# A change to a kernel

A Trainium2 kernel in raw Bass. Each change is traced through the code before it is run; then its result is given, and at the end why.

## The inputs

From the reference program:

~~~python
D_MODEL = 1024
BATCH = 1
SEQ = 256
DEPTH = 1
CONV_WIDTH = 512
CONV_K = 3
N_HEADS = 8
HEAD_DIM = 64
V_DIM = 2 * HEAD_DIM
ATTN_QK = N_HEADS * 2 * HEAD_DIM
ATTN_V = N_HEADS * V_DIM
Q_BLOCK = 128
N_BUCKETS = 32
MAX_DISTANCE = 128
N_EXPERTS = 32
TOP_K = 4
D_EXPERT = D_MODEL
SWIGLU_ALPHA = 1.702
SWIGLU_LIMIT = 7.0
MOE_BLOCK = 256
D_IN = 3 * CONV_WIDTH + 2 * ATTN_QK + ATTN_V + 2 * D_MODEL
EPS = 1e-6
kernel_name = "hybrid_conv_diffattn_moe_adaln_block"
_drawn_inputs = setup_inputs
def setup_inputs(seed: int = 0) -> dict:
    key = jax.random.key(seed)
    ks = jax.random.split(key, 32)
    f32 = jnp.float32
    L = DEPTH
    def nrm(k, shape, scale):
        return jax.random.normal(k, shape, f32) * scale
    return {
        'x': nrm(ks[0], (BATCH, SEQ, D_MODEL), 1.0),
        'c': nrm(ks[1], (BATCH, D_MODEL), 1.0),
        'w_ada': nrm(ks[2], (L, D_MODEL, 6 * D_MODEL), 0.5 * D_MODEL ** -0.5),
        'b_ada': nrm(ks[3], (L, 6 * D_MODEL), 0.02),
        'norm1_g': 1.0 + nrm(ks[4], (L, D_MODEL), 0.02),
        'norm2_g': 1.0 + nrm(ks[5], (L, D_MODEL), 0.02),
        'w_in': nrm(ks[6], (L, D_MODEL, D_IN), D_MODEL ** -0.5),
        'conv_w': nrm(ks[7], (L, CONV_K, CONV_WIDTH), CONV_K ** -0.5),
        'conv_b': nrm(ks[8], (L, CONV_WIDTH), 0.02),
        'w_out_conv': nrm(ks[9], (L, CONV_WIDTH, D_MODEL), CONV_WIDTH ** -0.5),
        'lambda_q1': nrm(ks[10], (L, HEAD_DIM), 0.1),
        'lambda_k1': nrm(ks[11], (L, HEAD_DIM), 0.1),
        'lambda_q2': nrm(ks[12], (L, HEAD_DIM), 0.1),
        'lambda_k2': nrm(ks[13], (L, HEAD_DIM), 0.1),
        'subln_g': 1.0 + nrm(ks[14], (L, V_DIM), 0.02),
        'w_o_attn': nrm(ks[15], (L, ATTN_V, D_MODEL), ATTN_V ** -0.5),
        'w_merge': nrm(ks[16], (L, D_MODEL, D_MODEL), D_MODEL ** -0.5),
        'w_router': nrm(ks[17], (L, D_MODEL, N_EXPERTS), D_MODEL ** -0.5),
        'b_router': nrm(ks[18], (L, N_EXPERTS), 0.01),
        'w_gate_up': nrm(ks[19], (L, N_EXPERTS, D_MODEL, 2 * D_EXPERT), D_MODEL ** -0.5),
        'b_gate_up': nrm(ks[20], (L, N_EXPERTS, 2 * D_EXPERT), 0.02),
        'w_down': nrm(ks[21], (L, N_EXPERTS, D_EXPERT, D_MODEL), D_EXPERT ** -0.5),
        'b_down': nrm(ks[22], (L, N_EXPERTS, D_MODEL), 0.02),
        'rel_bias_table': nrm(ks[23], (N_BUCKETS, N_HEADS), 0.5),
        'normf_g': 1.0 + nrm(ks[24], (D_MODEL,), 0.02),
    }
def setup_inputs(seed=0):
    import zlib
    import numpy as np
    out = dict(_drawn_inputs(seed))
    spreads = {}
    factors = {'norm1_g': 4.313,
     'norm2_g': 27.712,
     'conv_b': 57.152,
     'lambda_q1': 200.0,
     'lambda_q2': 200.0,
     'subln_g': 179.748,
     'b_router': 56.64,
     'b_gate_up': 64.0,
     'b_down': 200.0,
     'normf_g': 24.77,
     'lambda_k2': 6.813,
     'rel_bias_table': 7.046}
    for name, (base, spread) in spreads.items():
        noise = np.random.default_rng([zlib.crc32(name.encode()), seed]).standard_normal(out[name].shape)
        drawn = base * np.exp(spread * noise) if base else spread * noise
        out[name] = __import__('jax').numpy.asarray(drawn.astype(out[name].dtype))
    for name, factor in factors.items():
        out[name] = (out[name] * factor).astype(out[name].dtype)
    return out
~~~

## The kernel

This version passes the check below. Parts that the changes do not touch are left out, as marked.

~~~python
import math
from contextlib import ExitStack
import numpy as np
import concourse.bass as bass
from concourse import mybir
F32 = mybir.dt.float32
F32R = mybir.dt.float32r
I32 = mybir.dt.int32
ALU = mybir.AluOpType
ACT = mybir.ActivationFunctionType
AX = mybir.AxisListType.X
P = 128
D = 1024
S = 256
KD = D // P
T = S // P
CONV = 512
KC = CONV // P
H = 8
HD = 64
VD = 2 * HD
NB = 32
MAX_DISTANCE = 128
E = 32
TOPK = 4
F = 1024
CAP = 64
# ... lines 28 to 30 left out
LAM_INIT = 0.8 - 0.6 * math.exp(-0.3 * 0)
MASKED = -3.0e38
TAKEN = 3.0e38
SLOT = 2048
# ... lines 35 to 37 left out
ROUNDS = -(-S // CAP)
CATCH_UP = 8
# ... lines 40 to 49 stand in the diff
             GA0: 4608, GA1: 5120, GB0: 5632, GB1: 6144}
CHUNKS = [(p, j) for j in range(2) for p in (Q0, K0, V0)]
# ... lines 52 to 54 left out
ADA_FROM = 3
STREAM = [("w", n) for n in range(ADA_FROM)]
# ... lines 57 to 61 left out
STAGE, WIDE, WIDE_UNTIL = 3, 5, 16
BUFFER, BEFORE, USES = {}, {}, {}
# ... lines 64 to 66 left out
for _n in range(len(STREAM)):
    _wide = _wide and not (STREAM[_n][0] == "w" and STREAM[_n][1] > WIDE_UNTIL)
    _b = min(range(WIDE if _wide else STAGE), key=lambda b: _last.get(b, -1))
    BEFORE[_n] = _last.get(_b)
# ... lines 71 to 77 stand in the diff
         13: [("att", 6)], 14: [("att", 7)], 15: [("att", 8)], 16: [("att", 9)], 17: [("att", 10)],
         19: [("modt", 0)], 20: [("modt", 1)], 21: [("modt", 2)], 22: [("modt", 3)]}
# ... lines 80 to 83 left out
        self.eng, self.sem, self.n, self.base = eng, sem, 0, None
    def value(self):
        return self.n if self.base is None else self.base + self.n
    def done(self, ins):
        self.n += 1
        return ins.then_inc(self.sem, 1)
    def wait(self):
        self.eng.wait_ge(self.sem, self.value())
def dap(ap, offset, dims):
    return bass.AP(tensor=ap.tensor, offset=ap.offset + offset, ap=dims)
# ... lines 94 to 98 left out
def block_kernel(nc, x, c, w_ada, b_ada, norm1_g, norm2_g, w_in, conv_w, conv_b, w_out_conv,
# ... lines 100 to 102 left out
    with ExitStack() as ctx:
# ... lines 104 to 112 left out
        def sem(name):
            return ctx.enter_context(nc.semaphore(name))
        x_sb = sb("x_sb", T * D)[:, :].rearrange("p (t n) -> p t n", t=T)
# ... lines 116 to 127 left out
        r_work = sb("r_work", 2756)
        r_cu = sb("r_cu", 1544)
        cst = sb("cst", NCONST)
# ... lines 131 to 138 left out
        stage = [at(f"stage{n}", o, SLOT) for n, o in enumerate([*o_stage, o_gate, o_gate + 8192])]
        w_hi = [at(f"w_hi{n}", o_w[2 * n], SLOT, F32R)[:, :].rearrange("p (k n) -> p k n", k=4) for n in range(2)]
        w_lo = [at(f"w_lo{n}", o_w[2 * n + 1], SLOT, F32R)[:, :].rearrange("p (k n) -> p k n", k=4) for n in range(2)]
        x_hi = at("x_hi", o_hh, 2048, F32R)[:, :].rearrange("p (k n) -> p k n", k=KD)
        x_lo = at("x_lo", o_hl, 2048, F32R)[:, :].rearrange("p (k n) -> p k n", k=KD)
# ... lines 144 to 148 left out
        r_bada = at("r_bada", o_bp, 2048)
        ada_first = [at(f"ada_first{n}", o, SLOT)
                     for n, o in enumerate([o_oh, o_ol, o_k, o_gb, o_bias, o_oh, o_ol, o_k])]
# ... lines 152 to 154 left out
        xn = r_xn[:, :].rearrange("p (t n) -> p t n", t=T)
        hT = r_ht[:, :].rearrange("p (k n) -> p k n", k=KD)
# ... lines 157 to 166 left out
        bias_t = r_bias[:, :].rearrange("p (h n) -> p h n", h=H)
# ... lines 168 to 174 stand in the diff
        hot = r_conv[0:NB, 128:512]
        g_sb = r_conv[0:H, 512:896]
        rows = r_conv[0:NVEC, 896:1024]
        cs32 = r_cu[:, 1288:1544].rearrange("p (k n) -> p k n", k=KD)
        lam_rows = r_conv[0:1, 1280:1536].rearrange("p (a n) -> p a n", a=4)
        table = r_conv[0:NB, 1536:1544]
        lam_s = r_conv[0:1, 1544:1552]
        csig = r_conv[:, 1552:1560]
# ... lines 183 to 196 left out
        aT = r_work[:, 2240:2752].rearrange("p (c n) -> p c n", c=4)
        ident = cst[:, C_ID:C_ID + 128]
        tri = cst[:, C_TRI:C_TRI + 128]
# ... lines 200 to 205 stand in the diff
            used_small[0] += n
            assert used_small[0] <= NSMALL
            return small[:, used_small[0] - n:used_small[0]]
        vecT = piece(NVEC)
        modT = piece(48)
        a1 = piece(KD)
        a2 = piece(KD)
        wr = piece(KD * E).rearrange("p (k n) -> p k n", k=KD)
        wra = piece(KD * E).rearrange("p (k n) -> p k n", k=KD)
        wsh = piece(E)
        brb = piece(E)
        stat = piece(8)
# ... lines 218 to 221 left out
        nlam = piece(1)
# ... lines 223 to 241 left out
        ps = ctx.enter_context(nc.psum_tensor("ps", [P, 8, 512], F32))
        scratch = nc.dram_tensor("bias_rows", (H, 384), F32, kind="Internal").ap()
        first_landed = [sem(f"first{n}_landed") for n in range(KD)]
        stage_landed = [sem(f"stage{n}_landed") for n in range(WIDE)]
        slot_landed = [sem(f"slot{n}_landed") for n in range(NSLOT + TWICE)]
# ... lines 247 to 253 stand in the diff
        c_ready, lam_landed, lam_exp, lam_ready, lam_out = (sem("c_ready"), sem("lam_landed"), sem("lam_exp"),
                                                          sem("lam_ready"), sem("lam_out"))
        csig_ready = sem("csig_ready")
        g_made, g_ready, bias_whole = sem("g_made"), sem("g_ready"), sem("bias_whole")
        sumsq, xn_ready, x_turned = sem("sumsq"), sem("xn_ready"), sem("x_turned")
        xT_act, xT_dve = sem("xT_act"), sem("xT_dve")
        mod_ready, mod_turned, modT_ready = sem("mod_ready"), sem("mod_turned"), sem("modT_ready")
        gate_rows, gates_ready, a1_ready = sem("gate_rows"), sem("gates_ready"), sem("a1_ready")
        half_done, hi_ready, lo_ready = sem("half_done"), sem("hi_ready"), sem("lo_ready")
        h_hi_ready, h_lo_ready, conv_hi, conv_lo = sem("h_hi_ready"), sem("h_lo_ready"), sem("conv_hi"), sem("conv_lo")
# ... lines 264 to 291 left out
        r_x_ready, r_o_ready, r_x1_ready, r_fin_ready = (
            sem("r_x_ready"), sem("r_o_ready"), sem("r_x1_ready"), sem("r_fin_ready"))
        dve_step, act_step, pool_step = sem("dve_step"), sem("act_step"), sem("pool_step")
        def slot(j, parity):
            return NSLOT + j if j < TWICE and parity else j
# ... lines 297 to 303 stand in the diff
        def wait_front_used(eng, what):
            if what[0] == "ada":
                eng.wait_ge(ada_used, KD * what[1] + what[2] + 1)
            else:
                eng.wait_ge(lo_ready, what[1] + 1)
        def wait_product(eng, p, h):
            eng.wait_ge(half_done, 2 * LAST_CHUNK[p] + h + 1)
        def panel_bank(p, h):
            return 2 * p + h if p in (Q0, K0, V0) else h
        def wait_evacuated(eng, p, h):
            eng.wait_ge(bank_free[h], p + 1)
# ... lines 315 to 325 stand in the diff
                w = {OC0: w_out_conv, OC1: w_out_conv, WO0: w_o_attn, WO1: w_o_attn, MG0: w_merge, MG1: w_merge}[p]
                w, col = w[0].rearrange("(k p) n -> p k n", p=P), 512 * (p in (OC1, WO1, MG1))
            return w[:, 4 * j:4 * j + 4, col:col + 512]
        block = ctx.enter_context(nc.Block())
        @block.sync
        def _(sp):
            def load_slot(j, e, parity):
                n = slot(j, parity)
                if j < UP_SLOTS:
                    sp.dma_start(expert[n][:, :], w_gate_up[0, e, P * j:P * j + P, :]).then_inc(slot_landed[n], 16)
                else:
                    d = (j - UP_SLOTS) * 2 * P
                    src = w_down[0, e, d:d + 2 * P, :].rearrange("(k p) n -> p k n", p=P)
                    sp.dma_start(expert[n][:, :].rearrange("p (k n) -> p k n", k=2), src).then_inc(slot_landed[n], 16)
# ... lines 340 to 380 stand in the diff
                    sp.wait_ge(conv_lo, 1)
                elif early == 4:
                    wait_product(sp, OC1, 1)
                elif early == 5:
                    wait_evacuated(sp, OC1, 1)
# ... lines 386 to 427 left out
        def _(pool):
            own = Steps(pool, pool_step)
            def root(dst, src, n, t=0):
                w = slice(t, t + src.shape[1])
                own.done(nc.gpsimd.tensor_scalar(padded[:, w], src, 1.0 / n, EPS, ALU.mult, ALU.add))
                own.wait()
                return nc.gpsimd.tensor_tensor(dst, padded[:, w], minus_half[:, w], ALU.pow)
            def root_of_halves(t):
                own.done(nc.gpsimd.tensor_tensor(stat[:, 4 + t:5 + t], stat[:, 4 + t:5 + t], stat[:, 6 + t:7 + t],
# ... lines 437 to 443 stand in the diff
            pool.wait_ge(bias_back, 16)
            nc.gpsimd.affine_select(out=bias_t, in_=bias_t, compare_op=ALU.is_ge, fill=MASKED, base=2 * P - 1,
                                    pattern=[[0, H], [-1, S]], channel_multiplier=-1).then_inc(bias_whole, 1)
# ... lines 447 to 460 left out
            for t in range(T):
                nc.gpsimd.tensor_copy(acc[:, t, :], x_sb[:, t, :]).then_inc(acc_started, 1)
# ... lines 463 to 465 left out
        @block.tensor
# ... lines 467 to 521 stand in the diff
                elif p in (WO0, WO1):
                    hi, lo = o_hi, o_lo
                    pe.wait_ge(oT_ready, H)
                else:
                    hi, lo = x_hi, x_lo
                    pe.wait_ge(m_lo, 2 * j + 2)
                pe.wait_ge(lo_ready, n + 1)
                wh, wl = w_hi[n % 2], w_lo[n % 2]
# ... lines 530 to 544 stand in the diff
                                 for k in range(4) for x_part, w_part in ((hi, wh), (hi, wl), (lo, wh))]
                        groups = [parts]
                    else:
                        groups = []
                        for blk in range(2):
                            col = (2 * h + blk) * P
                            groups.append([(ps[:, bank, blk * S:blk * S + S], w_part[:, k, col:col + P],
                                            x_part[:, 4 * j + k, :])
                                           for k in range(4) for w_part, x_part in ((wh, hi), (wh, lo), (wl, hi))])
                    for group in groups:
                        for i, (out_ap, lhs, rhs) in enumerate(group):
# ... lines 556 to 561 stand in the diff
                    half = n // 4
                    for p in (Q0, K0) if half == 0 else (Q1, K1):
# ... lines 564 to 594 left out
                if 3 <= n <= H + 2:
# ... lines 596 to 599 left out
                    for t in range(T):
                        mm = pe.transpose(ps[:, 7, t * P:t * P + P], o_n[:, t, :], ident)
# ... lines 602 to 616 stand in the diff
                    r = 32 * (g + half)
                    mm = pe.matmul(ps[:, 6 + half, :], ones[r:r + 1, :], mod[b][r:r + 1, :], start=True, stop=True)
# ... lines 619 to 635 left out
            for n in range(len(CHUNKS)):
# ... lines 637 to 646 stand in the diff
                    else:
                        mod_step(step)
                if n == ROUTER_BIAS:
                    pe.wait_ge(wra_ready, 1)
                    pe.wait_ge(gates_ready, 2)
                    pe.matmul(ps[:, 7, 0:E], ones, wsh, start=True, stop=True).then_inc(bias_r_done, 1)
# ... lines 653 to 770 left out
        def _(act):
# ... lines 772 to 779 left out
            for t in range(T):
                act.wait_ge(x_landed, 16 * T)
                act.activation(xn[:, t, :], x_sb[:, t, :], ACT.Square, accum_out=stat[:, t:t + 1]).then_inc(sumsq, 1)
            act.wait_ge(vec_ready, 1)
# ... lines 784 to 800 stand in the diff
            def split(n):
                wait_chunk(act, ("w", n))
                if n >= 2:
                    act.wait_ge(half_done, 2 * (n - 2) + 2)
                src = front_chunk(STREAM.index(("w", n)))[0][:, :].rearrange("p (k n) -> p k n", k=4)
                act.activation(w_hi[n % 2], src, ACT.Copy).then_inc(hi_ready, 1)
# ... lines 807 to 831 left out
            def attention(n):
# ... lines 833 to 845 left out
                if 2 <= n <= H + 1:
                    act.wait_ge(pv_done, n - 1)
                    for t in range(T):
                        ins = own.done(act.activation(junk[:, 0:P], ps[:, 5, t * P:t * P + P], ACT.Square,
                                                      accum_out=oss[:, t:t + 1]))
                        own.wait()
                    act.activation(junk[:, P:P + 1], junk[:, 0:1], ACT.Copy).then_inc(osq_done, 1)
                if 3 <= n <= H + 2:
                    act.wait_ge(o_turned, n - 2)
# ... lines 855 to 875 stand in the diff
                    act.dma_start(bias_t, dap(scratch, 0, [[1, P], [384, H], [1, S]])).then_inc(bias_back, 16)
                for kind, step in AFTER.get(n, []):
# ... lines 878 to 931 left out
            for n, (half, t, bank) in enumerate(LAST_PARTS):
# ... lines 933 to 935 left out
                act.activation(junk2, acc[:, t, 512 * half:512 * half + 512], ACT.Square,
                               accum_out=stat[:, 4 + 2 * half + t:5 + 2 * half + t]).then_inc(fin_sumsq, 1)
        @block.vector
        def _(v):
            own = Steps(v, dve_step)
            def normalise(dst, src, r):
# ... lines 942 to 1003 stand in the diff
                src = front_chunk(STREAM.index(("w", n)))[0][:, :].rearrange("p (k n) -> p k n", k=4)
                v.tensor_tensor(w_lo[n % 2], src, w_hi[n % 2], ALU.subtract).then_inc(lo_ready, 1)
            def attention(n, between):
# ... lines 1007 to 1028 left out
                if n < H:
# ... lines 1030 to 1045 left out
                    ins.then_inc(attn_ready, 1)
                if 2 <= n <= H + 1:
# ... lines 1048 to 1050 left out
                    for t in range(T):
                        ins = normalise(o_n[:, t, :], ps[:, 5, t * P:t * P + P], ors[:, t:t + 1])
# ... lines 1053 to 1065 stand in the diff
                v.wait_ge(wr_landed, 32)
                own.done(v.tensor_tensor(wra, wr, modT[:, M_SH2:M_SH2 + KD].unsqueeze(2).broadcast_to([P, KD, E]),
                                         ALU.mult))
                own.wait()
                own.done(v.tensor_reduce(wsh, wra.rearrange("p k n -> p n k"), AX, ALU.add))
                own.wait()
# ... lines 1072 to 1105 left out
            def merged_lo(q):
                v.wait_ge(m_hi, q + 1)
                v.tensor_tensor(x_lo[:, 2 * q:2 * q + 2, :], mT[:, 2 * q:2 * q + 2, :], x_hi[:, 2 * q:2 * q + 2, :],
                                ALU.subtract).then_inc(m_lo, 1)
            def residual(half, t):
# ... lines 1111 to 1113 left out
                wait_product(v, p, t)
# ... lines 1115 to 1135 stand in the diff
                        conv_u(h)
                    elif p in (OC0, OC1):
# ... lines 1138 to 1140 left out
                    elif p == MG0:
                        residual(0, h)
# ... lines 1143 to 1152 stand in the diff
                if ends and p in (WO0, WO1):
# ... lines 1154 to 1333 left out
def constants():
    cst = np.zeros((P, NDRAM), np.float32)
    cst[:, C_ID:C_ID + P] = np.eye(P)
    cst[:, C_TRI:C_TRI + P] = np.triu(np.ones((P, P)), 1)
    cst[:, C_ONE:C_ONE + P] = 1.0
    cst[:, C_IOTA:C_IOTA + CAP] = 1 + np.arange(CAP)
# ... lines 1340 to 1345 stand in the diff
    return cst, hot
_INS = ["x", "c", "w_ada", "b_ada", "norm1_g", "norm2_g", "w_in", "conv_w", "conv_b", "w_out_conv",
# ... lines 1348 to 1353 left out
    cst, hot = constants()
# ... lines 1355 to 1363 left out
~~~

## The check

Each version is built for the chip and then run in the instruction-level simulator with its race detector on. The run must end, and the outputs must be finite and agree with the reference within bounds. A version can fail by a data race, a semaphore race, a deadlock, NaN or inf, wrong values, a read of memory that it has not written, or a refusal by the build. The simulator fills memory that was never written with NaN and refuses most reads of bytes that still belong to an earlier tile. The race detector takes semaphore waits and drains, with what follows from them, as order. Queue order serves between TensorE's matmuls and transposes, except in the row-tile case below; on another engine it does not order a compute instruction's write after an earlier compute instruction's read, whatever the distance. It also counts as data races, when nothing orders them, two engines on one PSUM bank and 32-partition quadrant, reads included; two matmuls from different row tiles of one tiling mode into one bank and quadrant; and two Pool instructions in which different Q7 cores both read or both write the same 16 partitions, the cores being counted from each operand's start partition. A wait on an engine's compute instruction covers its earlier compute instructions. Most reads of SBUF or PSUM bytes last written under another tensor's name are refused, padding included.

## Change 1, to the kernel above

~~~diff
--- before.py
+++ after.py
@@ -40,10 +40,11 @@
 LAST_PARTS = [(0, 0, 4), (1, 0, 5), (0, 1, 2), (1, 1, 7)]
 V_G1, V_G2, V_CB, V_CW, V_SUB, V_C = 0, 8, 16, 20, 32, 33
 NVEC = 41
+K_OF = [slice(0, 2), slice(2, 4), slice(4, 8)]
 M_SH1, M_SC1, M_SH2, M_SC2 = 0, 8, 24, 32
-C_ID, C_TRI, C_ONE, C_IOTA, C_THR, C_PAIR, C_QUAD = 0, 128, 256, 384, 448, 452, 454
-NCONST = 454
-NDRAM = 454 + 32
+C_ID, C_TRI, C_ONE, C_IOTA, C_THR, C_PAIR, C_FOUR, C_QUAD = 0, 128, 256, 384, 448, 452, 454, 455
+NCONST = 455
+NDRAM = 455 + 32
 NSMALL = 1300
 Q0, K0, V0, Q1, K1, V1, CB, CC, CU, GA0, GA1, GB0, GB1, OC0, OC1, WO0, WO1, MG0, MG1 = range(19)
 PANEL_COL = {CB: 0, CC: 512, CU: 1024, Q0: 1536, Q1: 2048, K0: 2560, K1: 3072, V0: 3584, V1: 4096,
@@ -71,7 +72,7 @@
     _last[_b] = _n
     _uses[_b] += 1
     BUFFER[_n], USES[_n] = _b, _uses[_b]
-BIAS_AFTER = 1
+BIAS_AFTER = 2
 STAGE_ORDER = sorted(range(STAGE), key=lambda b: _last[b])
 STAGE_LAST = [STREAM[_last[b]][1] for b in STAGE_ORDER]
 AFTER = {7: [("att", 0)], 8: [("att", 1)], 9: [("att", 2)], 10: [("att", 3)], 11: [("att", 4)], 12: [("att", 5)],
@@ -168,7 +169,8 @@
         ga = r_gate[:, 0:2048].rearrange("p (k n) -> p k n", k=KD)
         gb = r_gate[:, 2048:4096].rearrange("p (k n) -> p k n", k=KD)
         bada = r_bada[:, :].rearrange("p (b n) -> p b n", b=4)
-        mod = [bada[:, b, :] for b in range(4)]
+        mod_q = [r_work[:, 512 * q:512 * q + 512] for q in range(2)]
+        mod = [*mod_q, *(bada[:, b, :] for b in range(1, 4))]
         bT = r_conv[:, 0:1024].rearrange("p (k n) -> p k n", k=KC)
         cT = r_conv[:, 1024:2048].rearrange("p (k n) -> p k n", k=KC)
         cu = r_cu[:, 0:1032].rearrange("p (k n) -> p k n", k=KC)
@@ -200,6 +202,7 @@
         ones = cst[:, C_ONE:C_ONE + 128]
         iota = cst[:, C_IOTA:C_IOTA + CAP]
         pair_sum = cst[:, C_PAIR:C_PAIR + 2]
+        four_sum = cst[:, C_FOUR:C_FOUR + 1]
         thr = cst[:, C_THR:C_THR + ROUNDS - 1]
         used_small = [0]
         def piece(n):
@@ -247,7 +250,7 @@
         ada_used, up_used, down_used = sem("ada_used"), sem("up_used"), sem("down_used")
         x_landed, rows_landed, ada_b_landed = sem("x_landed"), sem("rows_landed"), sem("ada_b_landed")
         ada_rest_landed = sem("ada_rest_landed")
-        bada_cleared = sem("bada_cleared")
+        ada_h_landed, bada_cleared = sem("ada_h_landed"), sem("bada_cleared")
         bias_in, bias_out, bias_back = sem("bias_in"), sem("bias_out"), sem("bias_back")
         wr_landed, late_landed, nf_landed = sem("wr_landed"), sem("late_landed"), sem("nf_landed")
         vec_turned, vec_ready = sem("vec_turned"), sem("vec_ready")
@@ -297,7 +300,8 @@
         def wait_slot(eng, j, m, parity):
             eng.wait_ge(slot_landed[slot(j, parity)], 16 * m + 16 if j < TWICE else 16 * (2 * m + parity) + 16)
         def front_chunk(n):
-            return stage[BUFFER[n]], stage_landed[BUFFER[n]], 16 * USES[n]
+            halves = BUFFER[n] in (BUFFER[0], BUFFER[1])
+            return stage[BUFFER[n]], stage_landed[BUFFER[n]], 16 * USES[n] + 16 * halves
         def wait_chunk(eng, what):
             _, landed, value = front_chunk(STREAM.index(what))
             eng.wait_ge(landed, value)
@@ -315,11 +319,14 @@
         win = w_in[0].rearrange("(k p) n -> p k n", p=P)
         x_dram = x[0].rearrange("(t p) n -> t p n", p=P)
         out_dram = out[0].rearrange("(t p) n -> t p n", p=P)
-        def front_source(what):
+        def front_source(what, half=0):
             if what[0] == "ada":
                 _, b, k = what
                 return w_ada[0, P * k:P * k + P, SLOT * b:SLOT * b + SLOT]
             p, j = CHUNKS[what[1]]
+            if what[1] < 2:
+                first = win[:, 2 * what[1] + half, PANEL_COL[Q0]:PANEL_COL[Q0] + 512]
+                return dap(first, 0, [list(first.ap[0]), [PANEL_COL[K0] - PANEL_COL[Q0], 2], [1, 512]])
             if p in PANEL_COL:
                 w, col = win, PANEL_COL[p]
             else:
@@ -340,41 +347,62 @@
             for t in range(T):
                 sp.dma_start(x_sb[:, t, :], x_dram[t]).then_inc(x_landed, 16)
             sp.dma_start(cst[:, :], consts[:, 0:NCONST]).then_inc(rows_landed, 16)
-            def ada_half(half):
+            def ada_quarter(q):
+                for c in range(2):
+                    n = 2 * q + c
+                    for j in range(4):
+                        row = P * (4 * c + j)
+                        src = w_ada[0, row:row + P, 0:SLOT].rearrange("p (g q n) -> p g q n", g=2, q=4)[:, :, q, :]
+                        dst = ada_first[n][:, 512 * j:512 * j + 512].rearrange("p (g n) -> p g n", g=2)
+                        sp.dma_start(dst, src).then_inc(first_landed[n], 16)
+                    if n == 0:
+                        sp.wait_ge(bada_cleared, 2)
+                        for qq in range(2):
+                            sp.dma_start(mod_q[qq][0:1, :].rearrange("p (g n) -> p g n", g=2),
+                                         dap(b_ada, 256 * qq, [[0, 1], [1024, 2], [1, 256]])).then_inc(ada_b_landed, 16)
+                    if n == 1:
+                        for i, v in enumerate((lambda_q1, lambda_k1, lambda_q2, lambda_k2)):
+                            sp.dma_start(lam_rows[:, i, :], v).then_inc(lam_landed, 16)
+            def ada_half():
                 for c in range(4):
-                    n = 4 * half + c
+                    n = 4 + c
                     if n >= 5:
                         sp.wait_ge(ada_used, n - 4)
                     for j in range(2):
                         row = P * (2 * c + j)
-                        src = w_ada[0, row:row + P, 0:SLOT].rearrange("p (g h n) -> p g h n", g=2, h=2)[:, :, half, :]
+                        src = w_ada[0, row:row + P, 0:SLOT].rearrange("p (g h n) -> p g h n", g=2, h=2)[:, :, 1, :]
                         dst = ada_first[n][:, 1024 * j:1024 * j + 1024].rearrange("p (g n) -> p g n", g=2)
                         sp.dma_start(dst, src).then_inc(first_landed[n], 16)
-                    if n == 0:
-                        for i, v in enumerate((lambda_q1, lambda_k1, lambda_q2, lambda_k2)):
-                            sp.dma_start(lam_rows[:, i, :], v).then_inc(lam_landed, 16)
-                        sp.dma_start(table, rel_bias_table).then_inc(bias_in, 16)
-                        sp.dma_start(hot, buckets).then_inc(bias_in, 16)
-                    if n == 1:
-                        sp.wait_ge(bada_cleared, 1)
+                    if n == 4:
                         for g in range(2):
-                            sp.dma_start(bada[32 * g:32 * g + 32, 0:2, :],
-                                         dap(b_ada, 1024 * g, [[0, 32], [512, 2], [1, 512]])).then_inc(ada_b_landed, 16)
-            ada_half(0)
+                            sp.dma_start(bada[32 * g:32 * g + 1, 1, :],
+                                         dap(b_ada, 1024 * g + 512, [[0, 1], [1, 512]])).then_inc(ada_h_landed, 16)
+            ada_quarter(0)
             for n, what in enumerate(STREAM):
+                if what == ("w", 1):
+                    ada_quarter(1)
+                    sp.dma_start(table, rel_bias_table).then_inc(bias_in, 16)
+                    sp.dma_start(hot, buckets).then_inc(bias_in, 16)
                 if what == ("w", 3):
-                    ada_half(1)
+                    ada_half()
                 buf, landed, _ = front_chunk(n)
                 if BEFORE[n] is not None:
                     wait_front_used(sp, STREAM[BEFORE[n]])
-                dst = buf[:, :] if what[0] == "ada" else buf[:, :].rearrange("p (k n) -> p k n", k=4)
-                sp.dma_start(dst, front_source(what)).then_inc(landed, 16)
+                if what[0] == "ada":
+                    dst = buf[:, :]
+                elif what[1] < 2:
+                    dst = buf[:, 1024:2048].rearrange("p (q n) -> p q n", q=2)
+                    sp.dma_start(buf[:, 0:1024].rearrange("p (q n) -> p q n", q=2),
+                                 front_source(what)).then_inc(landed, 16)
+                else:
+                    dst = buf[:, :].rearrange("p (k n) -> p k n", k=4)
+                sp.dma_start(dst, front_source(what, 1)).then_inc(landed, 16)
                 early = EARLY.get(what[1]) if what[0] == "w" else None
                 if early == 0:
                     sp.wait_ge(x_turned, 1)
                 elif early == 1:
-                    sp.wait_ge(h_hi_ready, 2)
-                    sp.wait_ge(h_lo_ready, 2)
+                    sp.wait_ge(h_hi_ready, 4)
+                    sp.wait_ge(h_lo_ready, 3)
                 elif early == 2:
                     sp.wait_ge(scores_read, H)
                 elif early == 3:
@@ -437,7 +465,8 @@
                                                  ALU.add))
                 own.wait()
                 return root(stat[:, 2 + t:3 + t], stat[:, 4 + t:5 + t], D, t)
-            nc.gpsimd.memset(r_bada[:, 0:1024], 0.0).then_inc(bada_cleared, 1)
+            nc.gpsimd.memset(r_work[:, 0:1024], 0.0).then_inc(bada_cleared, 1)
+            nc.gpsimd.memset(r_bada[:, 512:2048], 0.0).then_inc(bada_cleared, 1)
             own.done(nc.gpsimd.memset(minus_half, -0.5))
             pool.wait_ge(sumsq, 2)
             root(stat[:, 2:4], stat[:, 0:2], D).then_inc(r_x_ready, 1)
@@ -467,55 +496,96 @@
         def _(pe):
             pe.wait_ge(rows_landed, 16 * 7)
             pe.transpose(ps[:, 7, 0:NVEC], rows, ident[0:NVEC, 0:NVEC]).then_inc(vec_turned, 1)
-            pe.wait_ge(bias_in, 32)
-            pe.matmul(ps[0:H, 6, 0:384], table, hot, start=True, stop=True).then_inc(g_made, 1)
-            for t in range(T):
-                pe.wait_ge(xn_ready, t + 1)
-                for k in range(KD):
-                    m = pe.transpose(ps[:, 2 + k // 2, (k % 2) * S + t * P:(k % 2) * S + t * P + P],
-                                     xn[:, t, k * P:k * P + P], ident)
-            m.then_inc(x_turned, 1)
-            pe.wait_ge(lam_out, 1)
-            pe.wait_ge(vec_ready, 1)
-            pe.matmul(ps[:, 7, 0:1], ones[0:1, :], lam_s[:, 4:5], start=True, stop=True).then_inc(lam_ready, 1)
+            def turn_x():
+                for t in range(T):
+                    pe.wait_ge(xn_ready, t + 1)
+                    for k in range(KD):
+                        m = pe.transpose(ps[:, 2 + k // 2, (k % 2) * S + t * P:(k % 2) * S + t * P + P],
+                                         xn[:, t, k * P:k * P + P], ident)
+                m.then_inc(x_turned, 1)
+            def bias_rows():
+                pe.wait_ge(bias_in, 32)
+                pe.wait_ge(modT_ready, 2)
+                pe.matmul(ps[0:H, 7, 128:512], table, hot, start=True, stop=True).then_inc(g_made, 1)
+            def lam_column():
+                pe.wait_ge(lam_out, 1)
+                pe.matmul(ps[:, 7, 16:17], ones[0:1, :], lam_s[:, 4:5], start=True, stop=True).then_inc(lam_ready, 1)
             def ada_chunk(b, k):
                 if k == 0:
-                    pe.wait_ge(mod_ready, b + 1)
+                    pe.wait_ge(mod_ready, b + 2)
                 wait_chunk(pe, ("ada", b, k))
                 buf = front_chunk(STREAM.index(("ada", b, k)))[0]
                 for g in range(4):
                     m = pe.matmul(ps[32 * g:32 * g + 32, 6, :], cs32[:, k, :], buf[:, 512 * g:512 * g + 512],
                                   start=(k == 0), stop=(k == KD - 1))
                 m.then_inc(ada_used, 1)
-            def ada_first_chunk(half, c):
-                if c == 0 and half == 0:
+            def ada_quarter_chunk(q, c):
+                if c == 0 and q == 0:
                     pe.wait_ge(c_ready, 1)
-                    pe.wait_ge(g_ready, 1)
                 elif c == 0:
                     pe.wait_ge(mod_ready, 1)
-                pe.wait_ge(first_landed[4 * half + c], 32)
+                pe.wait_ge(first_landed[2 * q + c], 64)
+                for r in range(4):
+                    m = pe.matmul(ps[32 * r:32 * r + 32, 6, :], cs32[:, 4 * c + r, :],
+                                  ada_first[2 * q + c][:, 512 * r:512 * r + 512], start=(c == 0), stop=(c == 1))
+                m.then_inc(ada_used, 1)
+            def ada_half_chunk(c):
+                if c == 0:
+                    pe.wait_ge(mod_ready, 2)
+                pe.wait_ge(first_landed[4 + c], 32)
                 for r in range(4):
                     m = pe.matmul(ps[32 * r:32 * r + 32, 6, :], cs32[:, 2 * c + r // 2, :],
-                                  ada_first[4 * half + c][:, 512 * r:512 * r + 512], start=(c == 0), stop=(c == 3))
+                                  ada_first[4 + c][:, 512 * r:512 * r + 512], start=(c == 0), stop=(c == 3))
                 m.then_inc(ada_used, 1)
             def mod_turn(b):
                 for j in range(4):
                     row = mod[b][:, j * P:j * P + P]
                     if b < 2:
+                        m = pe.matmul(ps[:, 7, j:j + 1], row, four_sum, start=True, stop=True)
+                    elif b == 2:
                         m = pe.matmul(ps[:, 7, 2 * j:2 * j + 2], row, pair_sum, start=True, stop=True)
                     else:
                         m = pe.transpose(ps[:, 7, j * P:j * P + P], row, ident)
                 m.then_inc(mod_turned, 1)
-            for c in range(4):
-                ada_first_chunk(0, c)
+            ada_quarter_chunk(0, 0)
+            turn_x()
+            ada_quarter_chunk(0, 1)
+            pe.wait_ge(vec_ready, 1)
             pe.wait_ge(mod_ready, 1)
-            pe.wait_ge(lam_ready, 2)
             mod_turn(0)
+            def product_pass(n, step):
+                if step == 0:
+                    pe.wait_ge(h_hi_ready, (1, 2, 2, 4)[n])
+                    pe.wait_ge(hi_ready, n + 1)
+                    if n < 2:
+                        pe.wait_ge(xT_act, 2)
+                        pe.wait_ge(xT_dve, 2)
+                elif step == 1:
+                    pe.wait_ge(h_lo_ready, min(n, 2) + 1)
+                else:
+                    pe.wait_ge(lo_ready, n + 1)
+                w_part = (w_hi, w_hi, w_lo)[step][n % 2]
+                x_part = (x_hi, x_lo, x_hi)[step]
+                for q in range(2):
+                    for blk in range(2 if n == 3 else 4):
+                        for k in range(4 if n == 3 else 2):
+                            if n == 3:
+                                bank, side, col = q, blk, (2 * q + blk) * P
+                                w_slice, x_slice = w_part[:, k, col:col + P], x_part[:, 4 + k, :]
+                            else:
+                                bank, side, col = 2 * q + blk // 2, blk % 2, blk * P
+                                w_slice, x_slice = w_part[:, 2 * k + q, col:col + P], x_part[:, 2 * n + k, :]
+                            m = pe.matmul(ps[:, bank, side * S:side * S + S], w_slice, x_slice,
+                                          start=(n == 0 and step == 0 and side == 0 and k == 0),
+                                          stop=(n == 3 and step == 2 and side == 1 and k == 3),
+                                          skip_group_check=True)
+                    if step == 2:
+                        m.then_inc(half_done, 1)
             def product(n):
                 p, j = CHUNKS[n]
                 if p in PANEL_COL:
                     hi, lo = x_hi, x_lo
-                    pe.wait_ge(h_lo_ready, 1 if n < 3 else 2)
+                    pe.wait_ge(h_lo_ready, 2 if n < 3 else 3)
                 elif p in (OC0, OC1):
                     hi, lo = b_hi, b_lo
                     pe.wait_ge(conv_lo, 1)
@@ -530,15 +600,13 @@
                 ends = n == LAST_CHUNK[p]
                 for h in range(2):
                     bank = panel_bank(p, h)
-                    if n in (1, 2):
+                    if n == 2:
                         pe.wait_ge(xT_act, 2)
                         pe.wait_ge(xT_dve, 2)
                     elif j == 0 and p > Q0:
                         wait_evacuated(pe, Q0 if p == Q1 else p - 1, h)
                     if n == 2 and h == 1:
-                        pe.wait_ge(mod_ready, 2)
-                        pe.wait_ge(modT_ready, 1)
-                        mod_turn(1)
+                        ada_half_chunk(3)
                     if p in (V0, V1, MG0, MG1):
                         toks = slice(h * P, h * P + P)
                         parts = [(ps[:, bank, :], x_part[:, 4 * j + k, toks], w_part[:, k, :])
@@ -556,6 +624,10 @@
                             first = group is groups[0] and j == 0 and i == 0
                             last = group is groups[-1] and ends and i == len(group) - 1
                             m = pe.matmul(out_ap, lhs, rhs, start=first, stop=last, skip_group_check=True)
+                            if n == 2 and h == 1 and i == 5:
+                                pe.wait_ge(mod_ready, 3)
+                                pe.wait_ge(lam_ready, 2)
+                                mod_turn(2)
                     m.then_inc(half_done, 1)
             def attention(n):
                 if n < H:
@@ -602,15 +674,15 @@
                     mm.then_inc(o_turned, 1)
             def mod_step(n):
                 if n < 2:
-                    pe.wait_ge(mod_ready, n + 3)
+                    pe.wait_ge(mod_ready, n + 4)
                     pe.wait_ge(oT_ready, H)
-                    pe.wait_ge(modT_ready, n + 2)
-                    mod_turn(n + 2)
+                    pe.wait_ge(modT_ready, n + 3)
+                    mod_turn(n + 3)
                     return
-                b, g = (2, 0) if n == 2 else (3, 2)
-                pe.wait_ge(mod_ready, 4)
+                b, g = (3, 0) if n == 2 else (4, 2)
+                pe.wait_ge(mod_ready, 5)
                 if n == 2:
-                    pe.wait_ge(modT_ready, 4)
+                    pe.wait_ge(modT_ready, 5)
                 else:
                     pe.wait_ge(gates_ready, 1)
                 for half in range(2):
@@ -637,10 +709,25 @@
                 what = STREAM.index(("w", n)) + 1
                 if what < len(STREAM) and STREAM[what][0] == "ada":
                     ada_chunk(*STREAM[what][1:])
-                if n in (1, 2):
-                    ada_first_chunk(1, 2 * n - 2)
-                    ada_first_chunk(1, 2 * n - 1)
-                product(n)
+                if n == 2:
+                    bias_rows()
+                    lam_column()
+                    for c in range(3):
+                        ada_half_chunk(c)
+                if n == 0:
+                    product_pass(0, 0)
+                    ada_quarter_chunk(1, 0)
+                    ada_quarter_chunk(1, 1)
+                    product_pass(0, 1)
+                    pe.wait_ge(mod_ready, 2)
+                    pe.wait_ge(modT_ready, 1)
+                    mod_turn(1)
+                    product_pass(0, 2)
+                elif n in (1, 3):
+                    for step in range(3):
+                        product_pass(n, step)
+                else:
+                    product(n)
                 for kind, step in AFTER.get(n, []):
                     if kind == "att":
                         attention(step)
@@ -784,17 +871,15 @@
             act.activation(csig, vecT[:, V_C:V_C + KD], ACT.Sigmoid).then_inc(csig_ready, 1)
             act.wait_ge(lam_exp, 1)
             act.activation(lam_s[:, 2:4], lam_s[:, 0:2], ACT.Exp).then_inc(lam_exp, 1)
-            act.wait_ge(g_ready, 1)
-            act.dma_start(scratch, g_sb).then_inc(bias_out, 16)
             act.wait_ge(x_turned, 1)
             for b in (1, 3):
                 act.activation(hT[:, 2 * b:2 * b + 2, :], ps[:, 2 + b, :].rearrange("p (k n) -> p k n", k=2),
                                ACT.Copy).then_inc(xT_act, 1)
-            def h_parts(half):
-                act.wait_ge(a1_ready, half + 1)
+            def h_parts():
+                act.wait_ge(a1_ready, 3)
                 act.wait_ge(xT_act, 2)
                 act.wait_ge(xT_dve, 2)
-                for k in range(4 * half, 4 * half + 4):
+                for k in (6, 7):
                     ins = act.activation(x_hi[:, k, :], hT[:, k, :], ACT.Identity, scale=a1[:, k:k + 1],
                                          bias=modT[:, M_SH1 + k:M_SH1 + k + 1])
                 ins.then_inc(h_hi_ready, 1)
@@ -855,21 +940,26 @@
                     act.activation(o_hi[:, n - 3, :].rearrange("p (t n) -> p t n", t=T), backward(ps[:, 7, 0:S], T),
                                    ACT.Copy, scale=sub[:, 0:1]).then_inc(oT_hi, 1)
             split(0)
-            h_parts(0)
             split(1)
-            for g in range(4):
-                act.dma_start(bada[32 * g:32 * g + 32, 2:4, :],
-                              dap(b_ada, SLOT + 512 * g, [[0, 32], [SLOT, 2], [1, 512]])).then_inc(ada_rest_landed, 16)
-            act.dma_start(wr, w_router[0].rearrange("(k p) n -> p k n", p=P)).then_inc(wr_landed, 16)
-            act.dma_start(brb, dap(b_router, 0, [[0, P], [1, E]])).then_inc(wr_landed, 16)
             for n, (p, j) in enumerate(CHUNKS):
+                if n == 1:
+                    act.wait_ge(g_ready, 1)
+                    act.dma_start(scratch, g_sb).then_inc(bias_out, 16)
                 if n == LAST_CHUNK[p]:
                     for h in range(2):
                         evacuate(p, h)
                 if n + 2 < len(CHUNKS):
                     split(n + 2)
                 if n == 1:
-                    h_parts(1)
+                    h_parts()
+                if n == 3:
+                    for g in range(4):
+                        act.dma_start(bada[32 * g:32 * g + 1, 2:4, :],
+                                      dap(b_ada, SLOT + 512 * g,
+                                          [[0, 1], [SLOT, 2], [1, 512]])).then_inc(ada_rest_landed, 16)
+                if n == 5:
+                    act.dma_start(wr, w_router[0].rearrange("(k p) n -> p k n", p=P)).then_inc(wr_landed, 16)
+                    act.dma_start(brb, dap(b_router, 0, [[0, P], [1, E]])).then_inc(wr_landed, 16)
                 if n == BIAS_AFTER:
                     act.wait_ge(bias_out, 16)
                     act.wait_ge(ada_used, 5)
@@ -942,62 +1032,70 @@
                 return v.tensor_scalar(dst, src, r, None, ALU.mult)
             v.wait_ge(vec_turned, 1)
             v.tensor_copy(vecT, ps[:, 7, 0:NVEC]).then_inc(vec_ready, 1)
+            v.wait_ge(csig_ready, 1)
+            own.done(v.tensor_tensor(csig, csig, vecT[:, V_C:V_C + KD], ALU.mult))
+            own.wait()
+            v.tensor_copy(cs32, csig.unsqueeze(2).broadcast_to([P, KD, 32])).then_inc(c_ready, 1)
+            v.wait_ge(r_x_ready, 1)
+            for t in range(T):
+                normalise(xn[:, t, :], x_sb[:, t, :], stat[:, 2 + t:3 + t]).then_inc(xn_ready, 1)
             v.wait_ge(lam_landed, 64)
             lam = lam_rows.rearrange("p (a b) n -> p a b n", b=2)
             own.done(v.tensor_tensor(lam[:, :, 0, :], lam[:, :, 0, :], lam[:, :, 1, :], ALU.mult))
             own.wait()
             v.tensor_reduce(lam_s[:, 0:2], lam[:, :, 0, :], AX, ALU.add).then_inc(lam_exp, 1)
-            v.wait_ge(g_made, 1)
-            v.tensor_copy(g_sb, ps[0:H, 6, 0:384]).then_inc(g_ready, 1)
-            v.wait_ge(csig_ready, 1)
-            own.done(v.tensor_tensor(csig, csig, vecT[:, V_C:V_C + KD], ALU.mult))
-            own.wait()
-            v.tensor_copy(cs32, csig.unsqueeze(2).broadcast_to([P, KD, 32])).then_inc(c_ready, 1)
-            v.wait_ge(r_x_ready, 1)
-            for t in range(T):
-                normalise(xn[:, t, :], x_sb[:, t, :], stat[:, 2 + t:3 + t]).then_inc(xn_ready, 1)
-            v.wait_ge(lam_exp, 2)
-            own.done(v.tensor_tensor(lam_s[:, 4:5], lam_s[:, 3:4], lam_s[:, 2:3], ALU.subtract))
-            own.wait()
-            v.tensor_scalar(lam_s[:, 4:5], lam_s[:, 4:5], -LAM_INIT, None, ALU.add).then_inc(lam_out, 1)
-            v.wait_ge(lam_ready, 1)
-            v.tensor_copy(nlam, ps[:, 7, 0:1]).then_inc(lam_ready, 1)
             v.tensor_scalar(sub, vecT[:, V_SUB:V_SUB + 1], 1.0 - LAM_INIT, None, ALU.mult)
             v.wait_ge(x_turned, 1)
             for b in (0, 2):
                 v.tensor_copy(hT[:, 2 * b:2 * b + 2, :],
                               ps[:, 2 + b, :].rearrange("p (k n) -> p k n", k=2)).then_inc(xT_dve, 1)
+            v.wait_ge(lam_exp, 2)
+            own.done(v.tensor_tensor(lam_s[:, 4:5], lam_s[:, 3:4], lam_s[:, 2:3], ALU.subtract))
+            own.wait()
+            v.tensor_scalar(lam_s[:, 4:5], lam_s[:, 4:5], -LAM_INIT, None, ALU.add).then_inc(lam_out, 1)
+            def bias_and_lam():
+                v.wait_ge(g_made, 1)
+                v.wait_ge(lam_ready, 1)
+                v.tensor_copy(g_sb, ps[0:H, 7, 128:512]).then_inc(g_ready, 1)
+                v.tensor_copy(nlam, ps[:, 7, 16:17]).then_inc(lam_ready, 1)
             def mod_rows(b):
-                v.wait_ge(ada_used, 4 * (b + 1) if b < 2 else KD * b)
-                v.wait_ge(ada_b_landed, 32)
-                if b >= 2:
+                v.wait_ge(ada_used, (2, 4, KD, 2 * KD, 3 * KD)[b])
+                v.wait_ge(ada_b_landed if b < 2 else ada_h_landed, 32)
+                if b >= 3:
                     v.wait_ge(ada_rest_landed, 64)
-                v.tensor_tensor(mod[b], ps[:, 6, :], bada[:, b, :], ALU.add).then_inc(mod_ready, 1)
+                v.tensor_tensor(mod[b], ps[:, 6, :], mod[b], ALU.add).then_inc(mod_ready, 1)
             def mod_cols(b):
                 v.wait_ge(mod_turned, b + 1)
                 if b < 2:
-                    dst = modT[:, 0:16].rearrange("p (g h j) -> p g h j", g=2, h=2)[:, :, b, :]
+                    dst = modT[:, 0:16].rearrange("p (g q j) -> p g q j", g=2, q=4)[:, :, b, :]
+                    src = ps[:, 7, 0:4].rearrange("p (g j) -> p g j", g=2)
+                elif b == 2:
+                    dst = modT[:, 0:16].rearrange("p (g h j) -> p g h j", g=2, h=2)[:, :, 1, :]
                     src = ps[:, 7, 0:8].rearrange("p (j g) -> p g j", g=2)
                 else:
-                    dst = modT[:, 16 * (b - 1):16 * b].rearrange("p (g j) -> p g j", g=4)
+                    dst = modT[:, 16 * (b - 2):16 * (b - 1)].rearrange("p (g j) -> p g j", g=4)
                     src = ps[:, 7, :].rearrange("p (j g r) -> p g j r", j=4, r=32)[:, :, :, 0]
                 v.tensor_copy(dst, src).then_inc(modT_ready, 1)
-            def scale1(half):
-                v.wait_ge(modT_ready, half + 1)
-                ks = slice(4 * half, 4 * half + 4)
-                v.scalar_tensor_tensor(out=a1[:, ks], in0=modT[:, M_SC1 + 4 * half:M_SC1 + 4 * half + 4], scalar=1.0,
-                                       in1=vecT[:, V_G1 + 4 * half:V_G1 + 4 * half + 4],
+            def scale1(b):
+                v.wait_ge(modT_ready, b + 1)
+                ks = K_OF[b]
+                v.scalar_tensor_tensor(out=a1[:, ks], in0=modT[:, M_SC1 + ks.start:M_SC1 + ks.stop], scalar=1.0,
+                                       in1=vecT[:, V_G1 + ks.start:V_G1 + ks.stop],
                                        op0=ALU.add, op1=ALU.mult).then_inc(a1_ready, 1)
-                v.wait_ge(a1_ready, half + 1)
-            def h_parts(half):
+                v.wait_ge(a1_ready, b + 1)
+            def h_parts(b):
+                ks = K_OF[b]
                 v.wait_ge(xT_act, 2)
                 v.wait_ge(xT_dve, 2)
-                for k in range(4 * half, 4 * half + 4):
+                for k in range(ks.start, ks.start + 2):
+                    ins = v.tensor_scalar(x_hi[:, k, :], hT[:, k, :], a1[:, k:k + 1],
+                                          modT[:, M_SH1 + k:M_SH1 + k + 1], ALU.mult, ALU.add)
+                ins.then_inc(h_hi_ready, 1)
+                for k in range(ks.start, ks.stop):
                     own.done(v.tensor_scalar(h_sb[:, k, :], hT[:, k, :], a1[:, k:k + 1],
                                              modT[:, M_SH1 + k:M_SH1 + k + 1], ALU.mult, ALU.add))
                 own.wait()
-                v.wait_ge(h_hi_ready, half + 1)
-                ks = slice(4 * half, 4 * half + 4)
+                v.wait_ge(h_hi_ready, b + 1 if b < 2 else 4)
                 v.tensor_tensor(x_lo[:, ks, :], h_sb[:, ks, :], x_hi[:, ks, :], ALU.subtract).then_inc(h_lo_ready, 1)
             def split(n):
                 v.wait_ge(hi_ready, n + 1)
@@ -1053,13 +1151,13 @@
                     ins.then_inc(o_ready, 1)
             def mod_step(n):
                 if n < 2:
-                    mod_cols(n + 2)
+                    mod_cols(n + 3)
                     return
                 v.wait_ge(gate_rows, n - 1)
                 v.tensor_copy((g1b if n == 2 else g2b).rearrange("p (b n) -> p b n", b=2),
                               ps[:, 6:8, :]).then_inc(gates_ready, 1)
             def router_weights():
-                v.wait_ge(modT_ready, 4)
+                v.wait_ge(modT_ready, 5)
                 own.done(v.scalar_tensor_tensor(out=a2, in0=modT[:, M_SC2:M_SC2 + KD], scalar=1.0,
                                                 in1=vecT[:, V_G2:V_G2 + KD], op0=ALU.add, op1=ALU.mult))
                 own.wait()
@@ -1115,21 +1213,25 @@
                 v.tensor_tensor(tmp, ps[:, t, :], g1b[:, cols], ALU.mult).then_inc(bank_free[t], 1)
                 wait_evacuated(v, p, t)
                 v.tensor_tensor(x_sb[:, t, cols], x_sb[:, t, cols], tmp, ALU.add).then_inc(x1_ready, 1)
-            mod_rows(0)
-            mod_cols(0)
-            scale1(0)
-            split(0)
-            h_parts(0)
-            split(1)
+            for b in range(2):
+                mod_rows(b)
+                mod_cols(b)
+                scale1(b)
+                h_parts(b)
+                split(b)
             for n, (p, j) in enumerate(CHUNKS):
                 if n == 1:
-                    mod_rows(1)
+                    bias_and_lam()
+                    mod_rows(2)
+                    mod_cols(2)
+                    scale1(2)
+                    h_parts(2)
                 def split_next():
                     if n + 2 < len(CHUNKS):
                         split(n + 2)
                 what = STREAM.index(("w", n))
                 if STREAM[what + 1:what + 2] and STREAM[what + 1][0] == "ada" and STREAM[what + 1][2] == KD - 1:
-                    mod_rows(STREAM[what + 1][1] + 1)
+                    mod_rows(STREAM[what + 1][1] + 2)
                 ends = n == LAST_CHUNK[p]
                 for h in range(2 if ends else 0):
                     if p == CU:
@@ -1143,10 +1245,6 @@
                 steps = AFTER.get(n, [])
                 if not steps or steps[0][0] != "att":
                     split_next()
-                if n == 1:
-                    mod_cols(1)
-                    scale1(1)
-                    h_parts(1)
                 if n == CONV_LO:
                     v.wait_ge(conv_hi, 1)
                     v.tensor_tensor(b_lo, bT, b_hi, ALU.subtract).then_inc(conv_lo, 1)
@@ -1340,6 +1438,7 @@
     cst[:, C_THR:C_THR + ROUNDS - 1] = CAP * np.arange(1, ROUNDS)
     for g in range(2):
         cst[[32 * g, 64 + 32 * g], C_PAIR + g] = 1.0
+    cst[[0, 32, 64, 96], C_FOUR] = 1.0
     cst[np.arange(P), C_QUAD + np.arange(P) % 32] = 1.0
     dist = np.maximum(S - 1 - np.arange(384), 0)
     hot = (distance_bucket(dist)[None, :] == np.arange(NB)[:, None]).astype(np.float32)
~~~

### Trace

1. Hunks in order.
 - Constants: `K_OF`, `C_FOUR`; cst is 455 wide, NDRAM 487.
 - `BIAS_AFTER` goes from 1 to 2.
 - `mod` gets five entries: two in `r_work[:, 0:1024]`, three in bada 1..3.
 - `four_sum` view; `ada_h_landed` semaphore.
 - `front_chunk` adds 16 for buffers 0 and 1; `front_source` gives combined Q0/K0 pieces for w0 and w1.
 - SP: quarters, then one half; the table load moves later; `early == 1` waits for 4 and 3.
 - Pool: memsets of r_work and bada.
 - PE: new order, `product_pass`, bias row and lambda column in bank 7, renumbered mod steps.
 - ACT: h_parts covers only k 6 and 7; the scratch, ada_rest and wr DMAs move.
 - DVE: reordered preamble, `bias_and_lam`, quarter mod_rows/mod_cols, x_hi written on DVE.
 - `constants()` fills C_FOUR.

2. Constants. `cst[[0, 32, 64, 96], C_FOUR] = 1.0` stands at column 454, inside the loaded `consts[:, 0:NCONST]`. C_QUAD starts at 455 and 455+32 = 487. The row of `cst` grows by 4 bytes; the total is in left-out lines, so no sum.

3. Quarter weights. The source `(g q n)` with g=2, q=4 gives n=256. Quarter q holds columns 256q..256q+255 of both shift and scale. Chunk n=2q+c takes rows 128(4c+j) into `ada_first[n][:, 512j:...]`. The PE multiplies `cs32[:, 4c+r, :]` with slice 512r into partitions 32r of bank 6. Over c=0,1, quadrant r sums k=r and k=4+r, and `four_sum` adds the four quadrants. The bias is only on partition 0: `dap(b_ada, 256 * qq, [[0, 1], [1024, 2], [1, 256]])`. It is counted once, because the memset zeroes the other rows. Each chunk has four DMAs, and `first_landed` 64 matches.

4. Columns. For b<2, mod_turn writes ps columns 0..3: j=0,1 shift, j=2,3 scale. The destination `(g q j)` has j=2: for b=1, modT columns 2,3 and 10,11. The half (b=2) has bias rows 0 and 32; quadrants 0,64 carry g=0 and 32,96 carry g=1, as `pair_sum` expects. It fills 4..7 and 12..15. b=3 fills 16:32, b=4 fills 32:48. All 48 columns are covered, and earlier columns still being read are not rewritten.

5. Are the zeros ordered before the bias? SP has `sp.wait_ge(bada_cleared, 2)` before the mod_q loads, and the bada row 1 load follows it on SP. `mod_rows` waits for `ada_b_landed` 32 (two DMAs) or `ada_h_landed` 32 (two). The ACT loads of bada 2..3 come at n=3, after ACT waited for `a1_ready` 3, which follows mod_rows(2) and so the clear. Four loads match 64. Rows other than 32g are zero; the transpose reader takes `[:, :, :, 0]`, and the gate matmul takes row r=32(g+half). Both name loaded rows.

6. Does r_work hold anything else early? Its views in lines 183 to 196 are left out; the one printed starts at 2240. The last PE read of mod[0] and mod[1] is mod_turn(1), which DVE waits for by `mod_turned`. ACT reaches later work only after `a1_ready` 3. That orders any later writer there.

7. Buffer reuse in ada_first: n=5 reuses n=0's place and waits for ada_used 1; n=6 waits for 2; n=7 waits for 3, the reader of n=2. n=3 and n=4 have their own. bias_t lies on n=4's place, and ACT waits for `ada_used` 5, exactly that reader. Counts are 2, 4, 8, then 16 and 24, as in the tuple of mod_rows; SP's `KD * b + k + 1` for streamed chunks still fits.

8. Combined weights. For w0, piece half=0 reads k=0, `PANEL_COL[K0] - PANEL_COL[Q0]` = 1024 apart, twice 512 columns; half=1 reads k=1. In the four-slot view the index is 2k+q, as in `w_part[:, 2 * k + q, ...]`, against `x_part[:, 2 * n + k]`. n=1 gives k 2,3. Banks `2 * q + blk // 2` are 0..3, those of panel_bank. n=3 adds Q0 for k 4..7 in banks 0,1; product(4) adds K0. No k is lost or doubled. First-use waits are 16+16=32 for two DMAs; later uses add 16 each to 32.

9. Written bits. A start occurs only at n=0, step 0, side 0, k=0, once per bank. Side 1 then finds clear bits and overwrites, and everything after accumulates. Banks 2 and 3 held the x transposes: `xT_act` 2 and `xT_dve` 2 are waited for first. product(2) opens banks 4,5 behind the same waits. Interleaved ada chunks use only bank 6, and turns use bank 7. The PSUM page's rule that a start clears its whole bank harms nothing here.

10. Bank 7 hand-overs. vecT is read before `vec_ready`. mod_turn(1) waits for `modT_ready` 1, bias_rows for 2. DVE reads bank 7 only after both `g_made` and `lam_ready` 1, so no PE write meets it. mod_turn(2) waits for `lam_ready` 2, posted by the second copy, which covers the g_sb copy too. bias_rows and lam_column both use row tile 0. Bank 6: (1,0) waits for mod_ready 1, the half for 2, ada_chunk(1,0) for 3. None is short by one.

11. h_hi_ready has two incrementing engines: can a wait be met wrongly? DVE posts 1 and 2. ACT posts only after `a1_ready` 3, which DVE gives after both. Waits are 1, 2 and 4, never 3. x_hi k 4,5 (DVE), x_hi 6,7 (ACT) and h_sb 4..7 all precede the subtract through own.wait and `h_hi_ready` 4. product(2) needs k 0..3, and h_lo_ready 2 gives them. From n=3 on, 3 is waited for.

12. Deadlock, first trips. PE (0,0) needs c_ready, which DVE now gives before any lambda wait. turn_x needs xn_ready, also before. mod_rows(0) takes ada_used 2; PE turns; DVE h_parts(0) and split(0); PE pass 0 step 0, then quarter 1, which lets mod_rows(1) run. PE pass steps 1 and 2 need h_lo 1 and lo 1, both before mod_rows(1). half_done 2 lets ACT split(2), so DVE split(2) gives lo_ready 3 at n=0.

13. Middle trip. DVE at n=1 waits for g_made, issued by PE at n=2's start after pass 1, whose h_lo 2 and lo 2 exist. lam_out was given in the preamble, and SP's table load has no cyclic wait. PE then does half chunks 0..2, product(2) h=0 on lo_ready 3, and chunk 3. Then at i=5 of 12 it waits for mod_ready 3; DVE's mod_rows(2) needs only ada_used 8, already issued. ACT at n=1 waits for g_ready, then half_done 4, then a1_ready 3; DVE's wait for h_hi 4 is met. PE n=3 gets lo_ready 4 from split(3) afterwards. No cycle appears.

14. Last trips: mod_step takes mod_ready 4 and 5 with modT_ready 3 and 4; gates and router use 5. The scratch DMA's read of g_sb is waited for by ACT at n=2, and its later hi_ready posts order DVE's reuse of r_conv. Operands are legal: Pool touches SBUF only, and DVE adds one PSUM with one SBUF input.

15. Weighing: no fault stands in the printed lines. The riskiest new access is the mod rows in `r_work[:, 0:1024]`, closed by `bada_cleared` 2 before the load and `mod_turned` after; the left-out r_work views and any unseen stage_landed or modT_ready waits remain. The forecast is a pass.

Verdict before the run: it passes the check (chance of passing: 84 in 100).

### Result

The version passed the check. It also gave the right result on a Trainium2 chip.

## Why change 1 passed

A near version failed with a semaphore race:

~~~text
SemaphoreRace: DVE (I-3898) waits for semaphore $136 ada_b_landed >= 32, which can be met by SP (I-116) (incremented it to 16), SP (I-117) (incremented it to 32) and also by SP (I-143) (incremented it to 48), SP (I-144) (incremented it to 64): on hardware the wait may pass after either.
~~~

From that version to this one:

~~~diff
--- before.py
+++ after.py
@@ -251,5 +251,5 @@
         x_landed, rows_landed, ada_b_landed = sem("x_landed"), sem("rows_landed"), sem("ada_b_landed")
         ada_rest_landed = sem("ada_rest_landed")
-        bada_cleared = sem("bada_cleared")
+        ada_h_landed, bada_cleared = sem("ada_h_landed"), sem("bada_cleared")
         bias_in, bias_out, bias_back = sem("bias_in"), sem("bias_out"), sem("bias_back")
         wr_landed, late_landed, nf_landed = sem("wr_landed"), sem("late_landed"), sem("nf_landed")
@@ -377,5 +377,5 @@
                         for g in range(2):
                             sp.dma_start(bada[32 * g:32 * g + 1, 1, :],
-                                         dap(b_ada, 1024 * g + 512, [[0, 1], [1, 512]])).then_inc(ada_b_landed, 16)
+                                         dap(b_ada, 1024 * g + 512, [[0, 1], [1, 512]])).then_inc(ada_h_landed, 16)
             ada_quarter(0)
             for n, what in enumerate(STREAM):
@@ -1061,5 +1061,5 @@
             def mod_rows(b):
                 v.wait_ge(ada_used, (2, 4, KD, 2 * KD, 3 * KD)[b])
-                v.wait_ge(ada_b_landed, 32 if b < 2 else 64)
+                v.wait_ge(ada_b_landed if b < 2 else ada_h_landed, 32)
                 if b >= 3:
                     v.wait_ge(ada_rest_landed, 64)
~~~

The easiest place to break was the count of bias rows landed. SP loads two quarter rows in `ada_quarter(0)` with `.then_inc(ada_b_landed, 16)`. It later loads two half rows under `if n == 4`. No printed wait in `ada_half` before those half loads shows that DVE has passed its wait for the quarter rows or that those rows have landed, because `ada_used` is waited for only when `n >= 5`.

This version gives the half rows their own semaphore, `ada_h_landed`. The line `v.wait_ge(ada_b_landed if b < 2 else ada_h_landed, 32)` can then be met only by the two loads it means.

The near version posted all four loads on `ada_b_landed` and waited for 32, then 64. Its message says the wait for 32 can be met by SP I-116 and I-117 and also by I-143 and I-144. These are the two quarter and the two half loads: in the printed code only those four post on `ada_b_landed` in the near version, in that order on SP, which gives the message's 16, 32, 48 and 64. The deciding rule is the message's: different increments must not be able to meet one wait. The Trainium skill's DMA page gives the chip's side: a DMA raises its semaphore in parts as its engines finish, so two in flight on one semaphore can fill each other's count. By that wait alone, `mod_rows(0)` or `mod_rows(1)` could then add a bias row that has not landed. No chip run of the near version is printed.

The trace in hindsight. The forecast was right. Step 5 came nearest: it matched `ada_b_landed` 32 and `ada_h_landed` 32 to two DMAs each. It never asked why two semaphores are needed, so the main risk was closed by a count alone. Step 11 asked that question of `h_hi_ready` only.

Step 13 is false in "DVE's mod_rows(2) needs only ada_used 8": it also waits for `ada_h_landed` 32, from SP's two loads at `n == 4`. No cycle follows, since those loads come before SP's first `ada_used` wait in `ada_half`.

Steps 2 and 6 leaned on left-out lines, for the space total and the views of r_work. The pass settles both for the simulator; the result says the chip output was right too.

To carry over. When a change adds later DMAs of the same kind on a queue, check whether they are ordered after the consumer's wait for the earlier ones or after the earlier ones have landed. If neither holds and one wait on a shared semaphore can be met by either group, matching totals are not enough; giving each group its own semaphore, or such an order, settles it.
